# A change to a kernel

A Trainium2 kernel in raw Bass. Each change is traced through the code before it is run; then its result is given, and at the end why.

## The inputs

From the reference program:

~~~python
D_MODEL = 1024
BATCH = 1
SEQ = 1024
DEPTH = 2
CHUNK = 64
CONV_WIDTH = 512
CONV_GROUPS = 8
CONV_K = 3
RWKV_WIDTH = 512
RWKV_HEAD = 64
RWKV_HEADS = RWKV_WIDTH // RWKV_HEAD
D_DECAY_LORA = 64
D_AAA_LORA = 64
D_GATE_LORA = 128
A_COLS = 3 * CONV_WIDTH
RWKV_COLS = 3 * RWKV_WIDTH + D_DECAY_LORA + D_AAA_LORA + D_GATE_LORA
EVEN_IN_COLS = A_COLS + RWKV_COLS
EVEN_MIX_WIDTH = CONV_WIDTH + RWKV_WIDTH
N_HEADS = 16
N_KV_HEADS = 2
GROUP = N_HEADS // N_KV_HEADS
HEAD_DIM = 64
WINDOW = 128
WINDOW_CHUNKS = WINDOW // CHUNK
BAND = WINDOW_CHUNKS * CHUNK
QKV_COLS = (N_HEADS + 2 * N_KV_HEADS) * HEAD_DIM
D_FF = 4 * D_MODEL
EPS = 1e-6
LNX_EPS = 64e-5
NEG_INF = -1e30
N_EVEN = (DEPTH + 1) // 2
N_ODD = DEPTH // 2
kernel_name = "hybrid_conv_rwkv7_swa_sink_encoder"
_drawn_inputs = setup_inputs
def setup_inputs(seed: int = 0) -> dict:
    key = jax.random.key(seed)
    ks = jax.random.split(key, 32)
    nrm = lambda k, shape, scale: jax.random.normal(k, shape, jnp.float32) * scale
    d = D_MODEL
    return {
        "x": nrm(ks[0], (BATCH, SEQ, d), 1.0),
        "norm_mix": 1.0 + nrm(ks[1], (DEPTH, d), 0.02),
        "norm_mlp": 1.0 + nrm(ks[2], (DEPTH, d), 0.02),
        "mlp_up": nrm(ks[3], (DEPTH, d, D_FF), d ** -0.5),
        "mlp_down": nrm(ks[4], (DEPTH, D_FF, d), D_FF ** -0.5),
        "w_in_ab": nrm(ks[5], (N_EVEN, d, EVEN_IN_COLS), d ** -0.5),
        "conv_w": nrm(ks[6], (N_EVEN, CONV_K, CONV_WIDTH), CONV_K ** -0.5),
        "shift_mu": jax.random.uniform(ks[7], (N_EVEN, RWKV_COLS), jnp.float32),
        "w0": jax.random.uniform(ks[8], (N_EVEN, RWKV_WIDTH), jnp.float32, -3.0, 1.0),
        "w_decay2": nrm(ks[9], (N_EVEN, D_DECAY_LORA, RWKV_WIDTH), 0.5 * D_DECAY_LORA ** -0.5),
        "a0": nrm(ks[10], (N_EVEN, RWKV_WIDTH), 0.1),
        "w_aaa2": nrm(ks[11], (N_EVEN, D_AAA_LORA, RWKV_WIDTH), 0.5 * D_AAA_LORA ** -0.5),
        "w_gate2": nrm(ks[12], (N_EVEN, D_GATE_LORA, RWKV_WIDTH), D_GATE_LORA ** -0.5),
        "k_k": 0.85 + nrm(ks[13], (N_EVEN, RWKV_WIDTH), 0.05),
        "k_a": 1.0 + nrm(ks[14], (N_EVEN, RWKV_WIDTH), 0.05),
        "r_k": nrm(ks[15], (N_EVEN, RWKV_HEADS, RWKV_HEAD), 0.1),
        "lnx_w": 1.0 + nrm(ks[16], (N_EVEN, RWKV_WIDTH), 0.02),
        "lnx_b": nrm(ks[17], (N_EVEN, RWKV_WIDTH), 0.02),
        "w_out_ab": nrm(ks[18], (N_EVEN, EVEN_MIX_WIDTH, d), EVEN_MIX_WIDTH ** -0.5),
        "w_qkv": nrm(ks[19], (N_ODD, d, QKV_COLS), d ** -0.5),
        "q_gain": 1.0 + nrm(ks[20], (N_ODD, HEAD_DIM), 0.02),
        "k_gain": 1.0 + nrm(ks[21], (N_ODD, HEAD_DIM), 0.02),
        "sinks": nrm(ks[22], (N_ODD, N_HEADS), 0.5),
        "w_o": nrm(ks[23], (N_ODD, N_HEADS * HEAD_DIM, d), (N_HEADS * HEAD_DIM) ** -0.5),
    }
def setup_inputs(seed=0):
    import zlib
    import numpy as np
    out = dict(_drawn_inputs(seed))
    spreads = {}
    factors = {'w_decay2': 3.162,
     'a0': 3.376,
     'k_k': 8.0,
     'k_a': 3.184,
     'lnx_w': 8.0,
     'lnx_b': 8.0,
     'q_gain': 8.0,
     'k_gain': 8.0,
     'sinks': 4.662}
    for name, (base, spread) in spreads.items():
        noise = np.random.default_rng([zlib.crc32(name.encode()), seed]).standard_normal(out[name].shape)
        drawn = base * np.exp(spread * noise) if base else spread * noise
        out[name] = __import__('jax').numpy.asarray(drawn.astype(out[name].dtype))
    for name, factor in factors.items():
        out[name] = (out[name] * factor).astype(out[name].dtype)
    return out
~~~

## The kernel

This version passes the check below. Parts that the changes do not touch are left out, as marked.

~~~python
from contextlib import ExitStack
import numpy as np
import concourse.bass as bass
from concourse import mybir
from concourse.alu_op_type import AluOpType as ALU
ACT = mybir.ActivationFunctionType
AXX = mybir.AxisListType.X
F32 = mybir.dt.float32
F32R = mybir.dt.float32r
P = 128
D = 1024
S = 1024
KD = D // P
HALF = 512
NT = S // P
RH = 64
# ... lines 17 to 20 left out
LEVELS = 6
# ... lines 22 to 25 left out
C_ID, C_BLK, C_ONE, C_MU, C_MX, C_M0, C_RST, C_DIST = 0, 128, 256, 384, 640, 1408, 1536, 2048
C_END = C_DIST + 2 * WIN
# ... lines 28 to 31 left out
STAGE = {"in": (0, 0), "out": (26, 26), "mlp0": (34, 34), "qkv": (98, 130), "wo": (108, 140),
# ... lines 33 to 37 left out
def shape_constants():
# ... lines 39 to 46 left out
    for k in range(LEVELS):
        b = 2 << k
        c[:, C_MX + k * P:C_MX + (k + 1) * P] = (
# ... lines 50 to 59 left out
def hybrid_trunk(nc, x, norm_mix, norm_mlp, mlp_up, mlp_down, w_in_ab, conv_w, shift_mu, w0,
# ... lines 61 to 80 left out
    CON = at("constants", [C_END], 189)
# ... lines 82 to 97 left out
    AR = at("a_r_dec", [2, 4, 2, P], 32)
# ... lines 99 to 103 left out
    TOK = at("token_major", [4, 4 * P], 60)
    MTRB = at("mt_rb", [8, 2, P], 68)
    NTRK = at("nt_rk", [8, 2, P], 76)
# ... lines 107 to 111 left out
    XL = at("x_level", [8, P], 180)
    SS = at("state", [4, P], 184)
    SP_ = at("state_in", [4, P], 186)
    NV = at("nv_part", [4 * P], 104)
    UU = at("u_part", [4 * P], 106)
    T0, T1, T2, T3, T4 = (at(f"prep_t{n}", [4, P], 108 + 2 * n) for n in range(5))
# ... lines 118 to 131 left out
    with ExitStack() as ctx:
        PS = ctx.enter_context(nc.psum_tensor("ps", [P, 8, HALF], F32))
        def sem(name):
            return ctx.enter_context(nc.semaphore(name))
# ... lines 136 to 149 left out
        ident = CON[:, C_ID:C_ID + P]
        blk = CON[:, C_BLK:C_BLK + P]
        ones = CON[:, C_ONE:C_ONE + P]
        def vb(row, n=4, m=P):
            return VT[:, row:row + n].unsqueeze(2).to_broadcast([P, n, m])
        def over(ap, n):
            return ap.unsqueeze(1).to_broadcast([P, n, ap.shape[1]])
        def acc(a_slot, half=None):
            return (PS[:, 2 * a_slot:2 * a_slot + 2, :] if half is None
                    else PS[:, 2 * a_slot + half, :])
# ... lines 160 to 178 left out
        def load_stage(sp, name, src, units):
            u0, _ = STAGE[name]
# ... lines 181 to 183 left out
        def load_mlp(sp, l):
            u0, _ = STAGE[f"mlp{l}"]
# ... lines 186 to 219 left out
        acc_banks67 = PS[:, 6:8, :].rearrange("p b n -> p (b n)")
# ... lines 221 to 245 left out
        def norm_pool(pool, name):
            base = 13 * (NORMS[name] - 1)
            TT = nc.gpsimd.tensor_tensor
            for k in range(KD - 1):
# ... lines 250 to 252 left out
                TT((ST1 if k else ST2)[:, 0:S], X[:, k], X[:, k], ALU.mult).then_inc(sq_pool, 1)
                if k:
                    pool.wait_ge(sq_pool, base + 2 * k)
                    TT(ST2[:, 0:S], ST2[:, 0:S], ST1[:, 0:S], ALU.add).then_inc(sq_pool, 1)
        def norm_act(act, name, row):
            n, f = NORMS[name], H_FILL[name]
            act.wait_ge(acc_done, STAGE[name][1] + 2)
            for k in range(KD):
# ... lines 261 to 265 left out
                if k == 3:
                    act.wait_ge(ss_tok, n)
                    rms_root(act, PS[:, 4, 0:NT])
# ... lines 269 to 271 left out
        def rms_spread(act, n):
            act.wait_ge(rinv_tr, n + 1)
            nc.scalar.copy(RI[:, :], PS[:, 4:6, :].rearrange("p b n -> p (b n)")).then_inc(ri_done, 1)
# ... lines 275 to 290 left out
        def norm_between(t, name):
            n = NORMS[name]
            def sums():
                t.wait_ge(ss_add, n)
                for tile in range(NT):
                    m = nc.tensor.matmul(PS[:, 4, tile:tile + 1], ST2[:, tile * P:tile * P + P], ones[:, 0:1],
# ... lines 297 to 305 left out
        def bank(n):
            return PS[:, n, :].rearrange("p (a m) -> p a m", m=P)
# ... lines 308 to 385 left out
                    dve.wait_ge(acc_free[q], 3 * i + q + 3)
                    cu = ST2
                    nc.vector.tensor_tensor(cu[:, 2:S + 2], ST1[:, 0:S], WA[:, :], ALU.mult).then_inc(conv_step, 1)
                    dve.wait_ge(conv_step, 4 * g + 1)
                    dve.wait_ge(gl_free, g + 1)
                    nc.vector.tensor_scalar(GL[:, :], cu[:, 2:S + 2], w[2], None, ALU.mult).then_inc(conv_step, 1)
                    for n in (1, 0):
                        dve.wait_ge(conv_step, 4 * g + 3 - n)
                        nc.vector.scalar_tensor_tensor(GL[:, :], cu[:, n:S + n], w[n], GL[:, :], ALU.mult,
                                                       ALU.add).then_inc(conv_step, 1)
                    dve.wait_ge(conv_step, 4 * g + 4)
                    nc.vector.tensor_tensor(GL[:, :], GL[:, :], ST0[:, 0:S], ALU.mult).then_inc(conv_done, 1)
            dve.wait_ge(conv_done, 5)
            nc.vector.memset(ST0[:, 0:1], 0.0).then_inc(shift_zero, 1)
            nc.vector.memset(ST1[:, 0:1], 0.0).then_inc(shift_zero, 1)
            dve.wait_ge(shift_zero, 2)
            with dve.Fori(0, 6) as i:
                for j in range(2):
                    split_lo(dve, 1 - j, 12 + 2 * i + j + 1)
                    shift(dve, 2 * i + j, j, 6 + i, RKV[:, bass.ds(2 * i + j, 1), :])
            split_lo(dve, 1, 25)
            dve.wait_ge(gl_free, 5)
            shift(dve, 12, 0, 12, WA[:, :].unsqueeze(1))
            shift(dve, 13, 1, 12, GL[:, :].unsqueeze(1))
        def shift(dve, n, slot, half, dst):
            st = (ST0, ST1)[slot]
            dve.wait_ge(acc_done, 2 * half + slot + 3)
            dve.wait_ge(shift_done, n + 1)
            scale_out(dve, st[:, 1:S + 1], slot)
            dve.wait_ge(acc_free[slot], half + 2)
            nc.vector.tensor_tensor(dst, st[:, 0:S].unsqueeze(1), st[:, 1:S + 1].unsqueeze(1), ALU.subtract)\
                .then_inc(shift_diff, 1)
            dve.wait_ge(shift_diff, n + 1)
            mu = VT[:, bass.ds(V_MU + n, 1)]
            nc.vector.scalar_tensor_tensor(dst, dst, mu, st[:, 1:S + 1].unsqueeze(1), ALU.mult, ALU.add)\
                .then_inc(shift_done, 1)
        class Track:
            def __init__(self, name, steps):
                self.sem, self.steps, self.next = sem(name), steps, 0
            def done(self, instruction, step):
                assert self.steps[self.next] == step, (self.steps[self.next], step)
                self.next = (self.next + 1) % len(self.steps)
                instruction.then_inc(self.sem, 1)
# ... lines 429 to 439 stand in the diff
                            (("y", 0), ("y", 1), ("dt", 0), ("dtt", 0), ("dt", 1), ("dtt", 1))
                            if not (w == "dt" and k == LEVELS - 1)]
# ... lines 442 to 451 stand in the diff
        out_dve = Track("out_dve", ["d", "rcp", "m1", "m4", "yb"])
        out_pool = Track("out_pool", ["m2"])
        state_zero, ar_zero = sem("state_zero"), sem("a_r_pads_zero")
        def part(c, first):
            return RKV[:, first:first + 4, bass.ds(c * P, P)]
# ... lines 457 to 463 stand in the diff
        def is_first(c):
            return at_start(c, 1)
        def head_sums(ps, src):
            for p in range(NP_):
                m = nc.tensor.matmul(ps[:, 2 * p:2 * p + 2], src[:, p], blk[:, 0:P:RH], start=True, stop=True)
            return m
        def spread_back(ps, src):
            for p in range(NP_):
                m = nc.tensor.transpose(ps[:, p], src[:, p], ident)
            return m
        def by_head(ap, cols):
            return (ap.rearrange("p a (g m) -> p (a g) m", m=RH), cols.unsqueeze(2).to_broadcast([P, 2 * NP_, RH]))
        def prep_pool_step(pool, e, s, place):
            TT = nc.gpsimd.tensor_tensor
            if place == HEAD[0]:
                if not is_first(e):
                    prep_pe.wait(pool, e - 1, "za")
                    waited(pool, "pool")
                prep_pool.done(nc.gpsimd.tensor_copy(WAG[:, :], WA[:, bass.ds(e * P, P)]), "wag")
            if place == 0:
                prep_pool.done(nc.gpsimd.tensor_copy(VC[:, s], part(e, 8)), "vc")
            if place == 1:
# ... lines 486 to 496 stand in the diff
                prep_dve.wait(pool, e, "bon")
                prep_pool.done(TT(BON[:, s], BON[:, s], vb(V_LB), ALU.add), "lb")
        def prep_pe_step(t, e, s, place):
            if place == HEAD[0]:
                prep_pool.wait(t, e, "wag")
                for p in range(4):
                    m = nc.tensor.matmul(bank(7)[:, p], LOR[:, 0, p * P:(p + 1) * P], WAG[:, :],
                                         start=True, stop=True)
                prep_pe.done(m, "zw")
            if place == HEAD[1]:
                prep_dve.wait(t, e, "zws")
                for p in range(4):
                    m = nc.tensor.matmul(bank(7)[:, p], LOR[:, 1, p * P:(p + 1) * P], WAG[:, :],
                                         start=True, stop=True)
                prep_pe.done(m, "za")
            if place == 0:
                prep_dve.wait(t, e, "zas")
                if not is_first(e):
                    solve_act.wait(t, e - 1, "nv")
                prep_act.wait(t, e, "sq")
                prep_pe.done(head_sums(PS[:, 7], T6), "n2")
            if place == 2:
                prep_act.wait(t, e, "spread")
                prep_pe.done(spread_back(bank(7), T6), "nt")
            if place == 4:
                prep_dve.wait(t, e, "kkn")
                prep_pool.wait(t, e, "rk2")
                prep_pe.done(nc.tensor.matmul(bank(7), blk, T7[:, :], start=True, stop=True), "bon")
        def prep_act_step(act, e, s, place):
            A = nc.scalar.activation
            if place == HEAD[0]:
                prep_dve.wait(act, e, "kkr")
                prep_act.done(A(T6[:, :], T5[:, :], ACT.Square), "sq")
                prep_dve.wait(act, e, "zws")
                prep_act.done(A(T0[:, :], T0[:, :], ACT.Sigmoid), "sw")
            if place == HEAD[1]:
                prep_dve.wait(act, e, "zas")
                prep_act.done(A(T1[:, :], T1[:, :], ACT.Sigmoid), "a")
            if place == 0:
                prep_dve.wait(act, e, "dx")
                prep_act.done(A(GS[:, s], GSR[:, :], ACT.Exp, scale=-KAPPA), "g")
# ... lines 538 to 545 stand in the diff
                prep_dve.wait(act, e, "rcp")
                dst, src = by_head(T6[:, :], NR[:, :])
# ... lines 548 to 554 stand in the diff
                    rows = slice(RH * par, RH * par + RH)
                    prep_act.done(nc.scalar.copy(ARP[rows, :, par], AR[rows, s]), f"pad{par}")
        def prep_dve_step(dve, e, s, place):
            V, TT, STT = prep_dve, nc.vector.tensor_tensor, nc.vector.scalar_tensor_tensor
            k = part(e, 4)
            if place == HEAD[0]:
                if not is_first(e):
                    V.wait(dve, e - 1, "bon")
                V.done(TT(T5[:, :], k, vb(V_KK), ALU.mult), "kkr")
                prep_pe.wait(dve, e, "zw")
                V.done(TT(T0[:, :], bank(7), vb(V_W0), ALU.add), "zws")
            if place == HEAD[1]:
                prep_pe.wait(dve, e, "za")
                V.done(TT(T1[:, :], bank(7), vb(V_A0), ALU.add), "zas")
            if place == HEAD[2]:
                prep_act.wait(dve, e, "sw")
                flat = lambda ap: ap.rearrange("p a n -> p (a n)")
                V.done(nc.vector.tensor_tensor_scan(flat(T2[:, :]), CON[:, C_RST:C_RST + 4 * P], flat(T0[:, :]),
                                                    0.0, ALU.mult, ALU.add), "scan")
                V.wait(dve, e, "scan")
                V.done(nc.vector.tensor_copy(GSR[:, 0], T2[:, :, 63]), "mid")
                V.wait(dve, e, "mid")
                V.done(TT(GSR[:, 1], T2[:, :, 127], GSR[:, 0], ALU.subtract), "end")
# ... lines 578 to 606 stand in the diff
        def out_pe_step(t, o, place):
            if place == 0:
                solve_act.wait(t, o, "o")
                out_pe.done(nc.tensor.matmul(bank(6), blk, part(o, 4), start=True, stop=True), "mean")
            if place == 1:
# ... lines 612 to 618 stand in the diff
                out_dve.wait(t, o, "m1")
                for p in range(4):
                    m = nc.tensor.matmul(bank(6)[:, p], LOR[:, 2, p * P:(p + 1) * P], GL[:, bass.ds(o * P, P)],
                                         start=True, stop=True)
                out_pe.done(m, "gate")
        def out_act_step(act, o, place):
            if place == 0:
                out_dve.wait(act, o, "d")
                waited(act, "act")
                out_act.done(nc.scalar.activation(SQO, part(o, 4), ACT.Square), "sq")
            if place == 1:
                out_pe.wait(act, o, "var")
                out_act.done(nc.scalar.activation(VR[:, :], PS[:, 6, 0:2 * NP_], ACT.Sqrt, bias=VT[:, 91:92],
                                                  scale=1.0 / RH), "sd")
            if place == "root":
                out_dve.wait(act, o, "rcp")
                dst, src = by_head(SQO, VR[:, :])
                out_act.done(nc.scalar.copy(dst, src), "spread")
        def out_pool_step(pool, o, place):
            oo = part(o, 4)
            if place == 4:
                out_dve.wait(pool, o, "m1")
                waited(pool, "pool")
                out_pool.done(nc.gpsimd.tensor_tensor(oo, oo, vb(V_LW), ALU.mult), "m2")
# ... lines 643 to 662 stand in the diff
                O.done(TT(part(o, 0), oo, bank(6), ALU.mult), "yb")
        def chunk_pe(t, c, s, prep, outp):
            T, MM, TR = solve_pe, nc.tensor.matmul, nc.tensor.transpose
            prep_dve.wait(t, c, "bon")
            prep_pool.wait(t, c, "rk2")
            for q in range(4):
                for p in range(4):
                    src = (AR[:, s, p, 0], BK[:, s, 0, p], BK[:, s, 1, p], VC[:, s, p])[q]
                    m = TR(bank(q)[:, p], src, ident)
                T.done(m, f"tok{q}")
            if prep:
                prep_pe_step(t, c + 1, 1 - s, HEAD[0])
            prep_act.wait(t, c, "pad1")
            for q in two:
                for b in two:
                    if q == 0 and b == 0:
                        if not is_first(c):
                            solve_dve.wait(t, c - 1, "s1")
                    elif q == 0:
                        solve_act.wait(t, c, "tok3")
                    elif b == 0:
                        solve_act.wait(t, c, "tok1")
                    else:
                        solve_dve.wait(t, c, "m0")
                    for j in two:
                        m = MM(PS[:, PRODUCT_BANK[q, b] + j].rearrange("p (g a m) -> p g a m", g=2, m=P),
                               BK[:, s, q, 2 * b + j], ARP[:, 2 * b + j], start=True, stop=True)
                    T.done(m, f"p{q + 1}_{b}")
                if q == 0 and prep:
                    prep_pe_step(t, c + 1, 1 - s, HEAD[1])
            for b in two:
                solve_pool.wait(t, c, f"tt_{b}")
                solve_dve.wait(t, c, f"n{b}")
                for j in range(4):
                    m = TR(bank(3 * b)[:, j], TIT[:, 4 * b + j], ident)
                T.done(m, f"t0_{b}")
                if b == 0:
                    solve_dve.wait(t, c, "n1")
                    if prep:
                        prep_dve.wait(t, c + 1, "zas")
                    for h in range(8):
                        m = MM(PS[:, 7, RH * h:RH * h + RH], NTRK[:, h, 0], TOK[:, 3, RH * h:RH * h + RH],
# ... lines 705 to 716 stand in the diff
                        solve_dve.wait(t, c, f"t{k - 1}_{b}")
# ... lines 718 to 723 stand in the diff
                        solve_dve.wait(t, c, f"tt{k - 1}_{b}")
                    if k < LEVELS - 1:
                        for j in range(4):
                            m = MM(bank(3 * b + 1)[:, j], TIT[:, 4 * b + j], YL[:, 4 * b + j],
                                   start=True, stop=True)
                        T.done(m, f"dt{k}_{b}")
# ... lines 730 to 735 stand in the diff
                    lo = RH * (h % 2)
                    m = MM(PS[lo:lo + RH, 0, P * (h // 2):P * (h // 2) + P], TOK[:, 0, RH * h:RH * h + RH],
                           TIT[:, h], start=True, stop=True)
            T.done(m, "wt")
# ... lines 740 to 761 stand in the diff
                       skip_group_check=True)
            T.done(m, "s")
            for h in range(8):
                lo = RH * (h % 2)
                m = MM(PS[lo:lo + RH, 6, P * (h // 2):P * (h // 2) + P], UU[:, RH * h:RH * h + RH],
                       MTRB[:, h, 1], start=False, stop=True, skip_group_check=True)
            T.done(m, "o")
        def chunk_act(act, c, s, prep, outp):
            T = solve_act
            for q in range(4):
                solve_pe.wait(act, c, f"tok{q}")
                T.done(nc.scalar.copy(TOK[:, q], PS[:, q]), f"tok{q}")
            if prep:
                for place in HEAD:
                    prep_act_step(act, c + 1, 1 - s, place)
            solve_pe.wait(act, c, "t0_0")
            T.done(nc.scalar.copy(heads(TI, 0), bank(0)), "t0_0")
            solve_pe.wait(act, c, "nv")
            T.done(nc.scalar.copy(NV[:, :], PS[:, 7]), "nv")
            solve_pe.wait(act, c, "t0_1")
            T.done(nc.scalar.copy(heads(TI, 1), bank(3)), "t0_1")
            for k in range(LEVELS):
                for b in two:
                    solve_pe.wait(act, c, f"y{k}_{b}")
                    T.done(nc.scalar.copy(heads(YL, b), bank(3 * b)), f"y{k}_{b}")
                for place in (k, "root") if k == 1 else (k,):
                    if outp:
                        out_act_step(act, c - 1, place)
                    if prep:
                        prep_act_step(act, c + 1, 1 - s, place)
            solve_pe.wait(act, c, "wt")
            T.done(nc.scalar.copy(WT[:, :], bank(0)), "wt")
            solve_pe.wait(act, c, "z")
            T.done(nc.scalar.copy(ZZ[:, :], PS[:, 1]), "z")
            solve_pe.wait(act, c, "o")
            waited(act, "act")
            T.done(nc.scalar.copy(part(c, 4), bank(6)), "o")
        PRODUCT_BANK = {(0, 0): 4, (0, 1): 2, (1, 0): 0, (1, 1): 4}
        def chunk_dve(dve, c, s, prep, outp):
            T, TT = solve_dve, nc.vector.tensor_tensor
            if prep:
                prep_dve_step(dve, c + 1, 1 - s, HEAD[0])
            if not is_first(c):
                solve_pe.wait(dve, c - 1, "o")
            for q, dst in ((0, MTRB), (1, NTRK)):
                for b in two:
                    solve_pe.wait(dve, c, f"p{q + 1}_{b}")
                    T.done(TT(dst[:, 4 * b:4 * b + 4].rearrange("p h a m -> p h (a m)"),
                              PS[:, PRODUCT_BANK[q, b]:PRODUCT_BANK[q, b] + 2].rearrange(
                                  "p j (g m) -> p (j g) m", g=2),
# ... lines 812 to 817 stand in the diff
            if is_first(c):
                dve.wait_ge(state_zero, 1)
            else:
                T.wait(dve, c - 1, "s")
            T.done(TT(SP_[:, :], SS[:, :], G1M[:, s], ALU.mult), "s_in")
            for k in range(LEVELS):
                for b in two:
                    if k < LEVELS - 1:
                        solve_pe.wait(dve, c, f"dt{k}_{b}")
# ... lines 827 to 836 stand in the diff
            solve_pe.wait(dve, c, "s")
            T.done(TT(SS[:, :], bank(4), SP_[:, :], ALU.add), "s1")
            T.wait(dve, c, "s1")
            T.done(TT(SS[:, :], SS[:, :], GS[:, s, 1].unsqueeze(2).to_broadcast([P, 4, P]), ALU.mult), "s")
        def chunk_pool(pool, c, s, prep, outp):
            T, TT = solve_pool, nc.gpsimd.tensor_tensor
            if prep:
                prep_pool_step(pool, c + 1, 1 - s, HEAD[0])
            if not is_first(c):
                solve_pe.wait(pool, c - 1, "o")
            for b in two:
                solve_dve.wait(pool, c, f"m{b}")
                T.done(TT(heads(TIT, b), MTRB[:, 4 * b:4 * b + 4, 0], over(CON[:, C_M0:C_M0 + P], 4), ALU.mult),
                       f"i{b}")
# ... lines 851 to 859 stand in the diff
                    out_pool_step(pool, c - 1, k)
                if prep:
                    prep_pool_step(pool, c + 1, 1 - s, k)
            if prep:
                prep_pool_step(pool, c + 1, 1 - s, "end")
        def recurrence(engine, chunk, prep_step, out_step, before_last=None, beside_last=None):
            for place in PLACES:
                prep_step(engine, 0, 0, place)
            chunk(engine, 0, 0, True, False)
            with engine.Fori(0, (NT - 2) // 2) as i:
                for j in two:
                    chunk(engine, 2 * i + (1 + j), 1 - j, True, True)
            if before_last:
                before_last()
            chunk(engine, NT - 1, 1, False, True)
            for place in PLACES:
                out_step(engine, NT - 1, place)
                if beside_last:
                    beside_last(place)
        ya_back = sem("ya_back")
        SPLIT_AT = {0: (0, 1), "root": (2,), 3: (3,)}
        def mixed_source(k):
            return RKV[:, k + 8] if k < 4 else RKV[:, k - 4]
        def mixed_act(act, k):
            if k == 0:
                act.wait_ge(ya_back, 16)
            if k == 4:
                out_dve.wait(act, NT - 1, "yb")
            nc.scalar.copy(Hh[:, k], mixed_source(k)).then_inc(h_hi, 1)
            if k == 0:
                split_hi(act, 0, 13, 28)
        def mixed_dve(dve, k):
            h_lo_split(dve, 1, k, mixed_source(k))
            if k == 0:
                split_lo(dve, 0, 26)
        def beside(step):
            return lambda place: [step(k) for k in SPLIT_AT.get(place, ())]
        qk_sq, qk_ms, qk_sd, qk_rc, qk_ex, qk_tr, qk_norm = (
            sem("qk_squared"), sem("qk_mean_square"), sem("qk_root"), sem("qk_inverted"), sem("qk_expanded"),
            sem("qk_inverse_transposed"), sem("qk_normed"))
        k2_in, v_tr, v_tok = sem("k2_in"), sem("v_transposed"), sem("v_token_major")
        SQB = (SQ[:, 0:S], ST2[:, 0:S])
        STB = (ST0[:, 0:S], ST1[:, 0:S])
        def qkv_pe(t):
            u0, a0_ = STAGE["qkv"]
            def unit(j, slot, half, between, ready=None):
                product(t, slot, slot, a0_ // 2 + half, u0 + j, 8, P, 0, Hh, Hl, ready=ready, between=between)
            def mean_square(n, slot):
                t.wait_ge(qk_sq, n + 1)
                for tile in range(NT):
                    m = nc.tensor.matmul(PS[:, 4, 2 * tile:2 * tile + 2], SQB[slot][:, tile * P:tile * P + P],
                                         blk[:, 0:P:RH], start=True, stop=True)
                m.then_inc(qk_ms, 1)
            def spread(n, slot):
                t.wait_ge(qk_ex, n + 1)
                t.wait_ge(qk_norm, n + 2)
                for tile in range(NT):
                    m = nc.tensor.transpose(bank(6 + tile // 4)[:, tile % 4], SQB[slot][:, tile * P:tile * P + P], ident)
                m.then_inc(qk_tr, 1)
            def norm_steps(n, slot):
                return {3: lambda: mean_square(n, slot), 6: lambda: spread(n, slot)}
            def v_transposes():
                t.wait_ge(acc_free[1], a0_ // 2 + 2)
                t.wait_ge(pads_zero, 3)
                t.wait_ge(qk_norm, 3)
                for n in range(9):
                    m = nc.tensor.transpose(bank((6, 7, 5)[n // 4])[:, n % 4], VP[:, P * n:P * n + P], ident)
                m.then_inc(v_tr, 1)
# ... lines 928 to 937 left out
        def qkv_act(act):
            u0, a0_ = STAGE["qkv"]
            def inverse_root(n, slot):
# ... lines 941 to 943 left out
                nc.scalar.activation(QR[:, :], PS[:, 4, 0:2 * NT], ACT.Sqrt, bias=VT[:, 90:91], scale=1.0 / RH)\
# ... lines 945 to 962 left out
        def qkv_dve(dve):
# ... lines 964 to 984 left out
            for kv in two:
# ... lines 986 to 1007 left out
        q_pool = Track("q_tile_copied", ["q"])
        v_pool = Track("v_tile_copied", ["v"])
        p_pool = Track("probs_pool", ["p1", "p3"])
        sc_pe = Track("score_pe", [f"sc{g}" for g in range(4)])
        pv_pe = Track("value_pe", [f"t{w}{g}" for g in range(4) for w in "ab"] + ["pv"])
        sc_dve = Track("score_dve", [f"{w}{g}" for g in range(4) for w in ("b", "max", "neg")] + ["sink"])
        pv_dve = Track("value_dve", ["den", "rcp", "p0", "e0", "e1", "p2", "e2", "e3"])
        sc_act = Track("score_act", [f"e{g}" for g in range(4)] + ["sink"])
        pv_act = Track("value_act", [f"e{g}" for g in range(4)] + ["o0", "o1"])
        ptb_zero, nsnk_ok = sem("probs_rest_zero"), sem("minus_sinks_ready")
        slopes = [2.0 ** (-8.0 * (h + 1) / NQ) for h in range(NQ)]
        def score_banks(g):
            return PS[:, 2 * (g % 2):2 * (g % 2) + 2, 0:2 * WIN]
# ... lines 1021 to 1030 left out
        def score_products(t, tile, s, g):
# ... lines 1032 to 1037 left out
            for j in two:
# ... lines 1039 to 1055 left out
        def value_products(t, tile, s):
# ... lines 1057 to 1063 left out
            for kv in range(NKV):
                for n, pt in enumerate((PTA, PTB)):
                    for par in two:
                        o = PS[RH * par:RH * par + RH, 6 + kv].rearrange("p (a m) -> p a m", m=P)
# ... lines 1068 to 1080 left out
        def round_dve(dve, new, old, s):
            o = 1 - s
            first = C_DIST + WIN if at_start(new, 1) else C_DIST
            dist = CON[:, first:first + WIN]
# ... lines 1085 to 1156 left out
        def attention(engine, one_round):
            one_round(engine, 0, None, 0)
            one_round(engine, 1, 0, 1)
            with engine.Fori(0, (NT - 4) // 2) as i:
                for j in two:
# ... lines 1162 to 1177 left out
        def x_banks(tile):
            return PS[:, 2 * (tile % 2):2 * (tile % 2) + 2, :].rearrange("p b (k n) -> p (b k) n", n=P)
        @block.sync
        def _(sp):
            sp.dma_start(CON[:, 0:C_MU], consts[:, 0:C_MU]).then_inc(const_in, 16)
# ... lines 1183 to 1195 left out
            for half in two:
# ... lines 1197 to 1203 left out
            sp.dma_start(CON[:, C_MU:C_DIST], consts[:, C_MU:C_DIST]).then_inc(late_in, 16)
# ... lines 1205 to 1209 left out
            with sp.Fori(0, 7) as i:
                for j in two:
                    load_unit(sp, j, 12 + 2 * i + j, win[:, :, bass.ds(i * 256 + (1536 + P * j), P)])
            solve_pe.wait(sp, NT - 1, "p2_1")
# ... lines 1214 to 1217 left out
            sp.dma_start(CON[:, C_DIST:], consts[:, C_DIST:]).then_inc(dist_in, 16)
            for j in two:
                load_unit(sp, j, u0 + j, wqkv[:, :, S + P * j:S + P * j + P])
            with sp.Fori(0, 4) as i:
                for j in two:
# ... lines 1223 to 1226 left out
            for j in two:
                sp.sem_inc(out_dma[j], 16)
            with sp.Fori(0, NT // 2) as i:
                for j in two:
# ... lines 1231 to 1233 left out
            for j in two:
                sp.wait_ge(out_dma[j], 16 * (NT // 2 + 1))
        @block.gpsimd
        def _(pool):
# ... lines 1238 to 1257 left out
            def ya_read():
                prep_pool.wait(pool, NT - 1, "vc")
# ... lines 1260 to 1268 left out
            for kv in two:
# ... lines 1270 to 1279 left out
        def _(act):
# ... lines 1281 to 1314 left out
            residual_done(act, "end")
            with act.Fori(0, NT // 2) as i:
                for j in two:
# ... lines 1318 to 1321 left out
        def _(t):
# ... lines 1323 to 1326 left out
            nc.tensor.transpose(PS[:, 7, 0:V_ROWS], VROW[0:V_ROWS, :], ident[0:V_ROWS, 0:V_ROWS]).then_inc(vec_t, 1)
# ... lines 1328 to 1336 left out
            with t.Fori(1, 13) as i:
                for j in two:
                    product(t, j, j, i, 2 * i + j, 8, P, 0, Hh, Hl)
            t.wait_ge(late_in, 16 * N_LATE)
            recurrence(t, chunk_pe, prep_pe_step, out_pe_step)
# ... lines 1342 to 1349 left out
            with t.Fori(0, NT // 2) as i:
                for j in two:
# ... lines 1352 to 1357 left out
        def _(dve):
            dve.sem_inc(w_lo, 2)
            for j in two:
# ... lines 1361 to 1368 left out
            nc.vector.tensor_copy(VT[:, 0:V_ROWS], PS[:, 7, 0:V_ROWS]).then_inc(vec_ok, 1)
# ... lines 1370 to 1389 left out
            recurrence(dve, chunk_dve, prep_dve_step, lambda e, o, place: out_dve_step(e, o, 1, place),
# ... lines 1391 to 1409 left out
            with dve.Fori(0, NT // 2) as i:
                for j in two:
                    dve.wait_ge(out_tr, 2 * i + j + 3)
                    dve.wait_ge(out_dma[j], 16 * i + 16)
                    for q in two:
# ... lines 1415 to 1432 left out
~~~

## The check

Each version is built for the chip and then run in the instruction-level simulator with its race detector on. The run must end, and the outputs must be finite and agree with the reference within bounds. A version can fail by a data race, a semaphore race, a deadlock, NaN or inf, wrong values, a read of memory that it has not written, or a refusal by the build. The simulator fills memory that was never written with NaN and refuses most reads of bytes that still belong to an earlier tile.

## Change 1, to the kernel above

~~~diff
--- before.py
+++ after.py
@@ -429,11 +429,11 @@
             def wait(self, engine, chunk, step):
                 engine.wait_ge(self.sem, len(self.steps) * chunk + (self.steps.index(step) + 1))
         two = (0, 1)
-        prep_pool = Track("prep_pool", ["wag", "vc", "g1m", "r_dec", "rk", "rk2", "lb"])
+        prep_pool = Track("prep_pool", ["wag", "vc", "g1m", "rk", "rk2", "lb"])
         prep_pe = Track("prep_pe", ["zw", "za", "n2", "nt", "bon"])
         prep_act = Track("prep_act", ["sq", "sw", "a", "g", "e1", "e2", "e1x", "nrm", "spread", "pad0", "pad1"])
         prep_dve = Track("prep_dve", ["kkr", "zws", "zas", "scan", "mid", "end", "d", "dx", "ka", "k2", "max", "rcp",
-                                      "kkn", "a_dec", "b0", "b_dec", "k_dec", "bon"])
+                                      "r_dec", "kkn", "a_dec", "b0", "b_dec", "k_dec", "bon"])
         solve_pe = Track("solve_pe", ["tok0", "tok1", "tok2", "tok3", "p1_0", "p1_1", "p2_0", "p2_1", "t0_0", "nv",
                                       "t0_1"]
                          + [f"{w}{k}_{b}" for k in range(LEVELS) for w, b in
@@ -442,10 +442,10 @@
                          + ["wt", "z", "u", "s", "o"])
         solve_act = Track("solve_act", ["tok0", "tok1", "tok2", "tok3", "t0_0", "nv", "t0_1"]
                           + [f"y{k}_{b}" for k in range(LEVELS) for b in two] + ["wt", "z", "o"])
-        solve_dve = Track("solve_dve", ["m0", "m1", "n0", "n1", "s_in"]
+        solve_dve = Track("solve_dve", ["m0", "m1", "n0", "n1", "x0_0", "x0_1", "s_in"]
                           + [f"{w}{k}_{b}" for k in range(LEVELS) for b in two for w in ("t", "tt")
                              if not (w == "t" and k == LEVELS - 1)] + ["u", "s1", "s"])
-        solve_pool = Track("solve_pool", ["i0", "tt_0", "i1", "tt_1", "x0_0", "x0_1"]
+        solve_pool = Track("solve_pool", ["i0", "tt_0", "i1", "tt_1"]
                            + [f"x{k}_{b}" for k in range(1, LEVELS) for b in two])
         out_pe = Track("out_pe", ["mean", "var", "vt", "gate"])
         out_act = Track("out_act", ["sq", "sd", "spread"])
@@ -457,7 +457,9 @@
         def heads(ap, b):
             return ap[:, 4 * b:4 * b + 4]
         HEAD = ("before the masks", "between the masks", "after the masks")
-        PLACES = HEAD + (0, 1, "root", 2, 3, 4, 5, "end")
+        LEVEL = tuple((k, b) for k in range(LEVELS) for b in two)
+        PLACES = HEAD + LEVEL[0:2] + (0,) + LEVEL[2:4] + (1, "root") + sum(
+            ((k,) + LEVEL[2 * k:2 * k + 2] if k != 4 else LEVEL[8:10] + (4,) for k in (2, 3, 4, 5)), ()) + ("end",)
         SQO = ZZ.rearrange("p (a m) -> p a m", m=P)
         def at_start(tile, n):
             return isinstance(tile, int) and tile < n
@@ -486,11 +488,11 @@
                 prep_act.wait(pool, e, "e1")
                 prep_pool.done(TT(G1M[:, s], over(blk, 4), GS[:, s, 0].unsqueeze(2).to_broadcast([P, 4, P]),
                                   ALU.mult), "g1m")
-                prep_pool.done(TT(AR[:, s, :, 1], T2[:, :], part(e, 0), ALU.mult), "r_dec")
             if place == 2:
                 prep_dve.wait(pool, e, "k2")
                 waited(pool, "pool")
                 prep_pool.done(TT(T7[:, :], T0[:, :], part(e, 0), ALU.mult), "rk")
+            if place == 3:
                 prep_pool.wait(pool, e, "rk")
                 prep_pool.done(TT(T7[:, :], T7[:, :], vb(V_RK), ALU.mult), "rk2")
             if place == "end":
@@ -538,8 +540,8 @@
                 prep_act.done(A(T2[:, :], T3[:, :], ACT.Exp, scale=-KAPPA), "e1")
                 prep_act.wait(act, e, "e1")
                 prep_act.done(A(T3[:, :], T3[:, :], ACT.Exp, scale=KAPPA), "e2")
+            if place == 1:
                 prep_act.done(A(T4[:, :], T4[:, :], ACT.Exp, scale=-KAPPA), "e1x")
-            if place == 1:
                 prep_pe.wait(act, e, "n2")
                 prep_act.done(A(NR[:, :], PS[:, 7, 0:2 * NP_], ACT.Sqrt), "nrm")
             if place == "root":
@@ -548,7 +550,6 @@
                 prep_act.done(nc.scalar.copy(dst, src), "spread")
             if place == 5:
                 prep_dve.wait(act, e, "a_dec")
-                prep_pool.wait(act, e, "r_dec")
                 if not is_first(e):
                     solve_pe.wait(act, e - 1, "p2_1")
                 for par in two:
@@ -578,29 +579,35 @@
                 V.done(TT(T3[:, :], T2[:, :], GSR[:, 0].unsqueeze(2).to_broadcast([P, 4, P]), ALU.subtract), "d")
                 V.wait(dve, e, "d")
                 V.done(TT(T4[:, :], T3[:, :], T0[:, :], ALU.subtract), "dx")
-            if place == 0:
+            if place == (0, 1):
                 prep_act.wait(dve, e, "a")
                 V.wait(dve, e, "dx")
                 V.done(STT(T0[:, :], T1[:, :], -1.0, vb(V_KA), ALU.add, ALU.mult), "ka")
+            if place == (1, 0):
                 V.wait(dve, e, "ka")
                 V.done(STT(T0[:, :], T0[:, :], 1.0, k, ALU.add, ALU.mult), "k2")
-            if place == 1:
+            if place == (1, 1):
                 prep_act.wait(dve, e, "nrm")
                 V.done(nc.vector.tensor_scalar(NR[:, :], NR[:, :], 1e-12, None, ALU.max), "max")
                 V.wait(dve, e, "max")
                 V.done(nc.vector.reciprocal(NR[:, :], NR[:, :]), "rcp")
-            if place == 3:
+            if place == (2, 0):
+                V.done(TT(AR[:, s, :, 1], part(e, 0), T2[:, :], ALU.mult), "r_dec")
+            if place == (3, 0):
                 prep_pe.wait(dve, e, "nt")
                 V.done(TT(T5[:, :], T5[:, :], bank(7), ALU.mult), "kkn")
+            if place == (3, 1):
                 V.wait(dve, e, "kkn")
                 V.done(STT(AR[:, s, :, 0], T5[:, :], -1.0, T4[:, :], ALU.mult, ALU.mult), "a_dec")
+            if place == (4, 0):
                 V.wait(dve, e, "a_dec")
                 V.done(TT(T5[:, :], T5[:, :], T1[:, :], ALU.mult), "b0")
-            if place == 4:
+            if place == (4, 1):
                 V.wait(dve, e, "b0")
                 V.done(TT(BK[:, s, 0], T5[:, :], T3[:, :], ALU.mult), "b_dec")
+            if place == (5, 0):
                 V.done(TT(BK[:, s, 1], T0[:, :], T3[:, :], ALU.mult), "k_dec")
-            if place == 5:
+            if place == (5, 1):
                 prep_pe.wait(dve, e, "bon")
                 prep_pool.wait(dve, e, "vc")
                 V.done(TT(BON[:, s], bank(7), VC[:, s], ALU.mult), "bon")
@@ -612,7 +619,7 @@
                 out_act.wait(t, o, "sq")
                 out_dve.wait(t, o, "d")
                 out_pe.done(head_sums(PS[:, 6], SQO), "var")
-            if place == 3:
+            if place == 2:
                 out_act.wait(t, o, "spread")
                 out_pe.done(spread_back(bank(6), SQO), "vt")
             if place == 4:
@@ -643,20 +650,21 @@
         def out_dve_step(dve, o, s, place):
             O, TT = out_dve, nc.vector.tensor_tensor
             oo = part(o, 4)
-            if place == 0:
+            if place == (0, 0):
                 out_pe.wait(dve, o, "mean")
                 O.done(nc.vector.scalar_tensor_tensor(oo, bank(6), -1.0 / RH, oo, ALU.mult, ALU.add), "d")
-            if place == 1:
+            if place == (1, 1):
                 out_act.wait(dve, o, "sd")
                 O.done(nc.vector.reciprocal(VR[:, :], VR[:, :]), "rcp")
-            if place == 3:
+            if place == (3, 0):
                 out_pe.wait(dve, o, "vt")
                 O.done(TT(oo, oo, bank(6), ALU.mult), "m1")
-            if place == 5:
+            if place == (4, 1):
                 out_pool.wait(dve, o, "m2")
                 prep_pool.wait(dve, o, "lb")
                 waited(dve, "dve")
                 O.done(TT(oo, oo, BON[:, s], ALU.add), "m4")
+            if place == (5, 0):
                 O.wait(dve, o, "m4")
                 out_pe.wait(dve, o, "gate")
                 waited(dve, "dve")
@@ -705,12 +713,8 @@
                                start=True, stop=True)
                     T.done(m, "nv")
             for k in range(LEVELS):
-                if outp:
-                    out_pe_step(t, c - 1, k)
-                if prep:
-                    prep_pe_step(t, c + 1, 1 - s, k)
                 for b in two:
-                    solve_pool.wait(t, c, f"x{k}_{b}")
+                    (solve_pool if k else solve_dve).wait(t, c, f"x{k}_{b}")
                     if k == 0:
                         solve_act.wait(t, c, f"t0_{b}")
                     else:
@@ -718,6 +722,10 @@
                     for j in range(4):
                         m = MM(bank(3 * b)[:, j], XL[:, 4 * b + j], TI[:, 4 * b + j], start=True, stop=True)
                     T.done(m, f"y{k}_{b}")
+                if outp:
+                    out_pe_step(t, c - 1, k)
+                if prep:
+                    prep_pe_step(t, c + 1, 1 - s, k)
                 for b in two:
                     solve_act.wait(t, c, f"y{k}_{b}")
                     if k > 0:
@@ -730,6 +738,9 @@
                     for j in range(4):
                         m = MM(bank(3 * b + 2)[:, j], YL[:, 4 * b + j], TIT[:, 4 * b + j], start=True, stop=True)
                     T.done(m, f"dtt{k}_{b}")
+            for p in range(4):
+                MM(bank(4)[:, p], TOK[:, 2, P * p:P * p + P], TOK[:, 3, P * p:P * p + P], start=(p == 0),
+                   stop=False, skip_group_check=True)
             for b in two:
                 solve_dve.wait(t, c, f"tt{LEVELS - 1}_{b}")
                 for h in range(4 * b, 4 * b + 4):
@@ -740,22 +751,19 @@
             for h in range(8):
                 m = MM(PS[:, 1, RH * h:RH * h + RH], TIT[:, h], NV[:, RH * h:RH * h + RH], start=True, stop=True)
             T.done(m, "z")
-            for p in range(4):
-                MM(bank(4)[:, p], TOK[:, 2, P * p:P * p + P], TOK[:, 3, P * p:P * p + P], start=(p == 0),
-                   stop=False, skip_group_check=True)
+            if outp:
+                out_dve.wait(t, c - 1, "yb")
+            for h in range(8):
+                lo = RH * (h % 2)
+                MM(PS[lo:lo + RH, 6, P * (h // 2):P * (h // 2) + P], TOK[:, 3, RH * h:RH * h + RH],
+                   NTRK[:, h, 1], start=(h < 2), stop=False, skip_group_check=True)
             solve_act.wait(t, c, "wt")
             solve_dve.wait(t, c, "s_in")
             for p in range(4):
                 m = MM(bank(3)[:, p], WT[:, p], SP_[:, p], start=True, stop=True)
             T.done(m, "u")
-            if outp:
-                out_dve.wait(t, c - 1, "yb")
             for p in range(4):
-                MM(bank(6)[:, p], SP_[:, p], AR[:, s, p, 1], start=(p == 0), stop=False, skip_group_check=True)
-            for h in range(8):
-                lo = RH * (h % 2)
-                MM(PS[lo:lo + RH, 6, P * (h // 2):P * (h // 2) + P], TOK[:, 3, RH * h:RH * h + RH],
-                   NTRK[:, h, 1], start=False, stop=False, skip_group_check=True)
+                MM(bank(6)[:, p], SP_[:, p], AR[:, s, p, 1], start=False, stop=False, skip_group_check=True)
             solve_dve.wait(t, c, "u")
             for p in range(4):
                 m = MM(bank(4)[:, p], TOK[:, 1, P * p:P * p + P], UU[:, P * p:P * p + P], start=False, stop=True,
@@ -812,6 +820,10 @@
                               over(CON[:, C_MU:C_MU + 2 * P], 4), ALU.mult), f"{'mn'[q]}{b}")
                 if q == 0 and prep:
                     prep_dve_step(dve, c + 1, 1 - s, HEAD[1])
+            T.wait(dve, c, "m1")
+            for b in two:
+                T.done(TT(heads(XL, b), MTRB[:, 4 * b:4 * b + 4, 0], over(CON[:, C_MX:C_MX + P], 4), ALU.mult),
+                       f"x0_{b}")
             if prep:
                 prep_dve_step(dve, c + 1, 1 - s, HEAD[2])
             prep_pool.wait(dve, c, "g1m")
@@ -827,10 +839,10 @@
                         T.done(TT(heads(TI, b), heads(TI, b), bank(3 * b + 1), ALU.add), f"t{k}_{b}")
                     solve_pe.wait(dve, c, f"dtt{k}_{b}")
                     T.done(TT(heads(TIT, b), heads(TIT, b), bank(3 * b + 2), ALU.add), f"tt{k}_{b}")
-                if outp:
-                    out_dve_step(dve, c - 1, 1 - s, k)
-                if prep:
-                    prep_dve_step(dve, c + 1, 1 - s, k)
+                    if outp:
+                        out_dve_step(dve, c - 1, 1 - s, (k, b))
+                    if prep:
+                        prep_dve_step(dve, c + 1, 1 - s, (k, b))
             solve_pe.wait(dve, c, "u")
             solve_act.wait(dve, c, "z")
             T.done(TT(UU[:, :], PS[:, 3], ZZ[:, :], ALU.add), "u")
@@ -851,9 +863,8 @@
                 T.wait(pool, c, f"i{b}")
                 T.done(TT(heads(TIT, b), heads(TIT, b), over(ident, 4), ALU.add), f"tt_{b}")
             for k in range(LEVELS):
-                for b in two:
-                    if k > 0:
-                        solve_pe.wait(pool, c, f"y{k - 1}_{b}")
+                for b in two if k else ():
+                    solve_pe.wait(pool, c, f"y{k - 1}_{b}")
                     T.done(TT(heads(XL, b), MTRB[:, 4 * b:4 * b + 4, 0],
                               over(CON[:, C_MX + k * P:C_MX + (k + 1) * P], 4), ALU.mult), f"x{k}_{b}")
                 if outp:
~~~

### Trace

1. The diff, hunk by hunk:
- Tracks: "r_dec" leaves prep_pool and enters prep_dve after "rcp". "x0_0/x0_1" leave solve_pool and enter solve_dve after "n1".
- PLACES gains (k, b) entries.
- prep_pool: the r_dec multiply goes, and rk2 moves to place 3.
- prep_act: e1x moves to place 1. The pads lose their wait on prep_pool "r_dec".
- prep_dve: work is spread over (k, b) places, and r_dec writes AR[:, s, :, 1] at (2,0).
- out_pe: "vt" moves from 3 to 2. out_dve work is spread.
- chunk_pe: y products come before the out/prep steps, x0 is awaited on solve_dve, the bank 4 TOK product comes before "wt", and the bank 6 NTRK product comes before "u" and opens the group.
- chunk_dve: writes XL for level 0. chunk_pool: drops it.

2. Does `assert self.steps[self.next] == step` hold?
- prep_dve issues ka at (0,1), k2 at (1,0), max and rcp at (1,1), r_dec at (2,0), kkn at (3,0), a_dec at (3,1), b0 at (4,0), b_dec at (4,1), k_dec at (5,0), bon at (5,1). This is the list.
- prep_pool: wag, vc, g1m, rk, rk2, lb. prep_act: g, e1, e2, then e1x, nrm. out_pe: mean 0, var 1, vt 2, gate 4. out_dve: d, rcp, m1, m4, yb.
- solve_dve: m0, m1, n0, n1, x0_0, x0_1, s_in. solve_pool begins i0, tt_0, i1, tt_1, x1_0.
- Wait values come from `len(self.steps)`, so they follow the new lengths.

3. PLACES expands to HEAD, (0,0), (0,1), 0, (1,0), (1,1), 1, "root", 2, (2,0), (2,1), 3, (3,0), (3,1), (4,0), (4,1), 4, 5, (5,0), (5,1), "end". Each step matches its own key, and the tuples are hashable for `SPLIT_AT.get`.

4. r_dec on VectorE reads T2, which ScalarE's e1 wrote. Is e1 awaited? At (1,1) VectorE waits prep_act "nrm", step 8, and e1 is step 5 of the same counter on a strict FIFO engine. T2's next writer is scan, on VectorE itself, and that write follows later waits in its track. AR slot 1-s was last read by TensorE in chunk c-1, before "o", and chunk_dve waits `solve_pe.wait(dve, c - 1, "o")`. Both inputs are SBUF tensors over all partitions.

5. The removed wait on prep_pool "r_dec" protected the pad copies' read of AR. The pads still wait prep_dve "a_dec", step 15, and r_dec is step 13. TensorE's later reads of AR[..., 1] follow its "bon" wait.

6. e1x later: a_dec reads T4 at (3,1), after VectorE passed "nrm", step 8, while e1x is 7. T4's writer dx was awaited by ScalarE at place 0. e2 overwrites T3 only after its own wait on e1. Splitting ka and k2 keeps `V.wait(dve, e, "ka")`. rk at pool place 2 waits "k2", rk2 waits "rk", and TensorE's place 4 waits "rk2".

7. XL level 0 on VectorE. RAW: `T.wait(dve, c, "m1")` covers m0 and m1. WAR and WAW: the old readers are y5 of c-1, before "o", which VectorE has awaited; y5 waited on pool's x5, so that write is ordered too. The C_MX mask arrives in the same DMA as C_MU, `CON[:, C_MU:C_DIST]`, and the C_MU part is read just before. Pool's x1_b still waits y0_b, and y0_b waited x0_b, so the overwrite is ordered. Chunk 0 has no previous XL reader in this loop; an earlier tenant of those bytes stands in left-out lines.

8. Cyclic waits in level 0, middle chunk c=3. TensorE: y0_0 needs x0_0 and ScalarE's t0_0, both issued before the levels. Then place 0: mean waits "o" of chunk 2, and n2 waits zas, nv of chunk 3 and sq, all earlier on their engines. Then dt0 waits ScalarE's y0 copies, which precede its place 0. VectorE's (0,0) waits mean, already issued. ScalarE's sq waits "d" at (0,0), which needs only dtt0_0. No loop.

9. Levels 1 and 2. var (after y1) needs sq and d from level 0. sd needs var, VectorE's (1,1) needs sd and nrm, both at ScalarE place 1, and "root" then needs the two rcp. vt and nt (after y2) need the two spreads from "root", and y2 itself needs only t1 and x2. "root" waits for (1,1), which needs dtt1_1, issued before y2. Does ScalarE's "root" wait hold back anything (1,1) needs? No, the y1 copies come first.

10. Levels 3 to 5. m1 and kkn at (3,0) need vt and nt. TensorE's place 4 needs m1, kkn and rk2, all at level 3. Pool's m2 needs m1. VectorE's (4,1) needs m2, which sits behind x4, and x4 needs y3. y5 needs x5, behind m2. yb at (5,0) needs gate, issued after y4. bon at (5,1) needs bank 7 from place 4. All edges point backwards.

11. Prologue and tail. In the prologue VectorE stops at (1,1) for nrm, ScalarE's root for rcp, TensorE's place 2 for spread, VectorE's (3,0) for nt, TensorE's place 4 for kkn and rk2. This chain ends. In the tail `beside_last` at "root" comes after VectorE's rcp, so ScalarE can finish its root and copy k=2. At place 3, VectorE's split for k=3 now precedes m1, so it no longer follows vt. Would its target share bytes with SQO, which vt reads? The placements of Hh, Hl and ZZ are left out; no printed line shows an overlap.

12. Bank 6: is the earlier reader done each time? var waits "d", vt waits spread (after sd's read), gate waits m1, and the NTRK product waits yb. Chunk 0 skips that wait, with no out step having run.

13. Bank 6 flags. h=0 starts on partitions 0 to 63 and h=1 on 64 to 127, both on columns 0 to 127. The Trainium skill's PSUM page says a first matmul clears the whole bank, but only over the 32-partition quadrants it writes, so h=1 leaves h=0's bits alone. h=2 to 7 find clear bits and overwrite. All 512 columns on 128 partitions are then set, and the SP_ product with start=False adds, as does MTRB. Exactly one overwrite per element. NTRK is covered by the n0/n1 waits and TOK[:, 3] by "tok3".

14. Bank 4 earlier. Its last user is dt4_1 (3*1+1=4), read by VectorE's t4_1. TensorE waits `f"t{k - 1}_{b}"` at k=5, b=1, so that read is finished. Between the opening and "s" the writes go to banks 0, 1, 6 and 3. The concurrent VectorE read for tt5_1 is bank 5. The next chunk's p1_0 in banks 4 and 5 waits "s1".

15. Bank 7: n2 after nv's copy, nt after spread (after nrm's read), bon after kkn, the next zw after "bon". No pair is left open.

16. Weighing: the riskiest new access is the bank 4 accumulation begun before "wt", closed by the `t4_1` wait; next is the two-start opening of bank 6, closed by the quadrant rule. Step 11's unseen layout is the remaining doubt. The forecast is that the version passes.

Verdict before the run: it passes the check (chance of passing: 87 in 100).

### Result

The version passed the check.

## Why change 1 passed

A near version failed with a data race:

~~~text
RaceCondition: Single-core race (core 0)
READ(mt_rb_87) without proper synchronization with prior op WRITE(mt_rb_87) which is DVE instruction #145, but this READ is only synchronized with DVE instructions through #144.
Prior Instruction I-7944 : DVE TensorTensor wait:S[solve_pe]>=6 out=[dt.float32@mt_rb_87_set+1024:[[2048, 128], [1, 1024]]] in=[dt.float32@ps_set+1024:[[4096, 128], [1, 1024]], dt.float32@constants_63_set+384:[[2432, 128], [0, 4], [1, 256]]] op=AluOpType.mult  update:S[solve_dve]++1
[cut]
~~~

From that version to this one:

~~~diff
--- before.py
+++ after.py
@@ -821,4 +821,5 @@
                 if q == 0 and prep:
                     prep_dve_step(dve, c + 1, 1 - s, HEAD[1])
+            T.wait(dve, c, "m1")
             for b in two:
                 T.done(TT(heads(XL, b), MTRB[:, 4 * b:4 * b + 4, 0], over(CON[:, C_MX:C_MX + P], 4), ALU.mult),
@@ -888,5 +889,5 @@
                     beside_last(place)
         ya_back = sem("ya_back")
-        SPLIT_AT = {(0, 1): (0, 1), "root": (2,), (3, 1): (3,)}
+        SPLIT_AT = {0: (0, 1), "root": (2,), 3: (3,)}
         def mixed_source(k):
             return RKV[:, k + 8] if k < 4 else RKV[:, k - 4]
~~~

The easiest place to break was the level-0 XL write moved to VectorE. It reads `MTRB[:, 4 * b:4 * b + 4, 0]`, which the same engine wrote at steps m0 and m1.

`T.wait(dve, c, "m1")` orders both reads, since m1 is the second increment of the chunk in solve_dve.

The near version lacks that line. The blamed write has `wait:S[solve_pe]>=6`, which is p1_1 of chunk 0, and its output starts at element 1024, which is head 4, so it is m1.

The unsynchronized reader is not named. It is likely the x0_1 multiply. "Through #144" fits m0 being covered indirectly: TensorE waits m0 before p2_1, and VectorE waits p2_1 before n1. Nothing carried m1 back.

In the kernel before the change this level-0 product stood on Pool, behind `solve_dve.wait(pool, c, f"m{b}")`.

The deciding rule is that queue order does not make a same-engine read after a write safe. The message applies it, and the Trainium skill's VectorE page states it with measurements.

The near version also keys SPLIT_AT differently, which acts only in the tail, after the last chunk, while the blamed write is in chunk 0.

On a chip. No chip run of this version is shown, and a pass in the simulator leaves that open.

The trace in hindsight. The forecast was right. Step 7 decided it: it named the m1 wait as covering both m0 and m1, the very line whose absence gave the near version's race. The recounts hold: nrm 8, e1 5, e1x 7, r_dec 13, a_dec 15, dt4_1 in bank 4. Step 11 rested on the left-out placements of Hh, Hl and ZZ, and step 7 on left-out lines for the earlier tenant of XL. The pass settles both for the simulator.

To carry over. When an operation moves to the engine that produces its input, the old cross-engine wait goes with the move, so check that a wait that covers the last producing step, directly or indirectly, or an explicit drain precedes the first read. Here indirect waits reached m0 but not m1.
